# A change to a kernel

A Trainium2 kernel in Tile. Each change is traced through the code before it is run; then its result is given, and at the end why.

## The inputs

From the reference program:

~~~python
D_MODEL = 1024
BATCH = 1
SEQ = 512
DEPTH = 2
DEC_BATCH = 8
DEC_SEQ = 8
PAST_LEN = 4096
PAGE_SIZE = 128
N_MIXERS = 2
N_HGRN = (DEPTH + 1) // 2
N_S5 = DEPTH // 2
HG_HEAD_DIM = 128
HG_HEADS = D_MODEL // HG_HEAD_DIM
HG_QK_SCALE = HG_HEAD_DIM ** -0.5
CHUNK = 16
S5_GROUP = 16
S5_GROUPS = D_MODEL // S5_GROUP
S5_STATE = 64
D_FF = -(-8 * D_MODEL // (3 * 256)) * 256
PLE_DIM = 256
ALPHA = (2 * DEPTH) ** 0.25
BETA = (8 * DEPTH) ** -0.25
LN_EPS = 1e-5
RMS_EPS = 1e-6
kernel_name = 'hgrn2_s5_hybrid_decoder_step'
~~~

The reference program's inputs, by name, type and shape:

~~~text
x_prompt: float32 [1, 512, 1024]
x_sample: float32 [8, 8, 1024]
state_hgrn: float32 [1, 8, 8, 128, 128]
state_s5_re: float32 [1, 8, 64, 64]
state_s5_im: float32 [1, 8, 64, 64]
p_prompt: float32 [2, 1, 512, 256]
p_sample: float32 [2, 8, 8, 256]
hg_w_in: float32 [1, 1024, 4096]
hg_lower_bounds: float32 [1, 1024]
hg_gnorm_w: float32 [1, 128]
hg_w_out: float32 [1, 1024, 1024]
s5_a_re: float32 [1, 64, 64]
s5_a_im: float32 [1, 64, 64]
s5_b_re: float32 [1, 64, 64, 16]
s5_b_im: float32 [1, 64, 64, 16]
s5_c_re: float32 [1, 64, 16, 64]
s5_c_im: float32 [1, 64, 16, 64]
s5_d: float32 [1, 1024]
s5_log_step: float32 [1, 64]
s5_w_glu: float32 [1, 1024, 2048]
ln_mix_w: float32 [2, 1024]
ln_mix_b: float32 [2, 1024]
ffn_w_gate_up: float32 [2, 1024, 5632]
ffn_w_down: float32 [2, 2816, 1024]
ln_ffn_w: float32 [2, 1024]
ln_ffn_b: float32 [2, 1024]
ple_w_proj: float32 [2, 256, 1024]
ple_w_gate: float32 [2, 1024, 1024]
ple_norm_w: float32 [2, 1024]
~~~

## The kernel

This version passes the check below. Parts that the changes do not touch are left out, as marked.

~~~python
import math
from contextlib import ExitStack, contextmanager
import concourse.bass as bass
import concourse.tile as tile
from concourse import mybir
from concourse._compat import with_exitstack
FP32 = mybir.dt.float32
FP32R = mybir.dt.float32r
BF16 = mybir.dt.bfloat16
U32 = mybir.dt.uint32
ACT = mybir.ActivationFunctionType
OP = mybir.AluOpType
D = 1024
KD = D // 128
T = 576
NB = 288
NP = 512
H = 8
DFF = 2816
NF = DFF // 128
CHUNKS = [list(range(0, 8)), list(range(8, 16)), list(range(16, 22))]
ALPHA = 4.0 ** 0.25
QK = 128 ** -0.5
LN_EPS = 1e-5
RMS_EPS = 1e-6
NG = 64
BLOCKS = [[(0, 224), (512, 576)], [(224, 512)]]
KA = 28
R_W = 5
R_RAW = 2
LOAD_MM = 12
SPLIT_MM = 5
SCAN_STEPS = 14
OCT = 4
LNEXP = "natural_log_exp_and_others"
def weight_order():
    o = []
    for h in range(H):
        if h % 2 == 0:
            for k in range(KD):
                for c in range(2):
                    o.append(("hg_w_in", 0, k, 2 * D + h * 128 + c * 128))
        for part in (1, 0, 3):
            for k in range(KD):
                o.append(("hg_w_in", 0, k, part * D + h * 128))
    for m in range(KD):
        for k in range(KD):
            o.append(("hg_w_out", 0, k, m * 128))
    for i in range(2):
        if i == 1:
            for m in range(KD):
                for part in range(2):
                    for k in range(KD):
                        o.append(("s5_w_glu", 0, k, part * D + m * 128))
        for kind, c, f in ffn_order():
            if kind == "up":
                for part in range(2):
                    for k in range(KD):
                        o.append(("ffn_w_gate_up", i, k, part * DFF + f * 128))
            else:
                for m in range(KD):
                    for k in CHUNKS[c]:
                        o.append(("ffn_w_down", i, k, m * 128))
        if i == 0:
            o += ple_proj_order(0)
        for m in range(KD):
            for k in range(KD):
                o.append(("ple_w_gate", i, k, m * 128))
        if i == 0:
            o += ple_proj_order(1)
    return o
def ple_proj_order(i):
    return [("ple_w_proj", i, k, m * 128) for m in range(KD) for k in range(2)]
def ffn_order():
    out = []
    for c, fs in enumerate(CHUNKS):
        for j, f in enumerate(fs):
            out.append(("up", c, f))
            if j == 0 and c:
                out.append(("down", c - 1, None))
    out.append(("down", len(CHUNKS) - 1, None))
    return out
N_SLOTS = len(weight_order()) // 8
@with_exitstack
def hybrid_decoder_kernel(ctx: ExitStack, tc: tile.TileContext, a: dict):
    nc = tc.nc
    ctx.enter_context(tc.manual_schedule())
    const = ctx.enter_context(tc.tile_pool(name="const", bufs=1))
    xp = ctx.enter_context(tc.tile_pool(name="xp", bufs=1))
    wp = ctx.enter_context(tc.tile_pool(name="wp", bufs=1))
    psum = ctx.enter_context(tc.tile_pool(name="psum", bufs=1, space=bass.MemoryType.PSUM))
    def bank(tag, bufs):
        return psum.tile([128, 512], FP32, tag=tag, name=tag, bufs=bufs)
    def mm_bank():
        return bank("mm", 4)
    def tr_bank():
        return bank("tr", 2)
    cst = const.tile([128, 352], FP32, name="cst")
    nc.sync.dma_start(cst, a["cst"])
    ident = cst[:, 0:128]
    vmask = cst[:, 128:136]
    idpat = cst[:, 136:152]
    gnw = cst[:, 152:153]
    vec = const.tile([128, 11, KD], FP32, name="vec")
    nc.sync.dma_start(vec, a["vec"])
    eps = const.tile([128, 4], FP32, name="eps")
    nc.vector.memset(eps[:, 0:1], LN_EPS)
# ... lines 108 to 110 left out
    EPS_LN, EPS_RMS, ONE, ZERO = (eps[:, i:i + 1] for i in range(4))
    ones = {}
    for n in (128, 512, 1024):
        ones[n] = const.tile([128, 128], FP32, name=f"ones{n}")
        nc.vector.memset(ones[n], 1.0 / n)
    sgn = const.tile([128, 2], FP32, name="sgn")
# ... lines 117 to 120 left out
    SGN, NSG = sgn[:, 0:1], sgn[:, 1:2]
    xf_t = xp.tile([128, KD * T], FP32, name="xf")
    xf = xf_t.rearrange("p (b k c) -> p b k c", b=2, k=KD)
    xfh = xf_t.rearrange("p (k c) -> p k c", k=KD)
    XH, XL = {}, {}
    def block_tiles(kind, dtype, tiles, blk):
        tiles[blk] = XS[0].tile([128, KD, NB], dtype, tag=f"{kind}{blk}", name=f"{kind}{blk}")
        return tiles[blk]
    XS = []
    def act(out, in_, func, bias=None, scale=1.0):
        nc.scalar.activation(out, in_, func, bias=ZERO if bias is None else bias, scale=scale)
    def copy(out, in_):
        nc.scalar.activation(out, in_, ACT.Copy)
    def tt(out, x, y, op, eng=None):
        (eng or nc.vector).tensor_tensor(out, x, y, op=op)
    def stt(out, x, s, y, op0, op1):
        nc.vector.scalar_tensor_tensor(out, x, s, y, op0=op0, op1=op1)
    def f32(ap):
        return ap.bitcast(FP32)
# ... lines 140 to 143 left out
    def w_dma():
        i = st["dma"]
        if i >= N_SLOTS:
            return
        st["dma"] += 1
        raw_t[i] = wp.tile([128, 1024], FP32, tag="wraw", name="wraw", bufs=R_RAW)
        st["queue"].dma_start(raw_t[i], a["w"][i])
        loaded[i] = st["t"]
    def w_conv(force=False):
# ... lines 153 to 163 left out
        pool, _, bufs, _ = rings[n]
# ... lines 165 to 168 left out
        hi_t[i] = pool.tile([128, 1024], FP32R, tag="whi" + n, name="whi", bufs=bufs)
        lo_t[i] = pool.tile([128, 1024], FP32R, tag="wlo" + n, name="wlo", bufs=bufs)
# ... lines 171 to 174 left out
        return True
    def passed(n):
        st["t"] += n
        w_conv()
    @contextmanager
    def more_weights(bufs, limit):
        with tc.tile_pool(name="wx", bufs=bufs) as pool:
            rings["ext"] = [pool, bufs, bufs, limit]
            yield
            assert pos["freed"] >= limit
            del rings["ext"]
    pos = {"i": 0, "freed": 0}
    def take(n):
        p = pos["i"]
        pos["i"] += n
        return p
    def w_ap(p, width=128):
        s, o = divmod(p, 8)
        while s not in hi_t:
            w_conv(True)
        return hi_t[s][:, o * 128:o * 128 + width], lo_t[s][:, o * 128:o * 128 + width]
    def free_to(p):
        while (pos["freed"] + 1) * 8 <= p:
            n = owner.pop(pos["freed"])
            pos["freed"] += 1
            rings[n][1] += 1
    def mm3(out, whi, wlo, rhi, rlo, start, stop):
        nc.tensor.matmul(out, whi, rhi, start=start, stop=False)
        nc.tensor.matmul(out, whi, rlo, start=False, stop=False)
        nc.tensor.matmul(out, wlo, rhi, start=False, stop=stop)
        passed(1)
    def unit(out, p, ks, rh, rl, blk, first=True, last=True):
        n = len(ks)
        for j, k in enumerate(ks):
            hi, lo = w_ap(p + j)
            mm3(out, hi, lo, rh(k, blk), rl(k, blk), first and j == 0, last and j == n - 1)
            yield
    later, tails, slow = [], {}, []
    def after(n, blk, fn):
        later.append([n, blk, fn])
    def tick():
        for it in list(later):
            it[0] -= 1
            if it[0] <= 0:
                later.remove(it)
                it[2]()
        for b in list(tails):
            step(tails[b])
    def settle(blk):
        for it in list(later):
            if it[1] == blk:
                later.remove(it)
                it[2]()
        if blk in tails:
            run(tails.pop(blk))
    def go(g):
        for n, _ in enumerate(g):
            if n % 2:
                tick()
    def run(g):
        for _ in g:
            pass
    def step(g, n=1):
        for _ in range(n):
            if next(g, StopIteration) is StopIteration:
                return False
        return True
    def cols(blk):
        return slice(blk * NB, blk * NB + NB)
    def x_hi(k, blk):
        return XH[blk][:, k, :]
    def x_lo(k, blk):
        return XL[blk][:, k, :]
    class LayerNorm:
        def __init__(self, pool, blk, w, b, permute):
            self.pool, self.blk, self.w, self.b, self.permute = pool, blk, w, b, permute
            self.cs = None
        def t(self, tag, bufs=2):
            return self.pool.tile([128, NB], FP32, tag=tag, name=tag, bufs=bufs)
        def y(self, m):
            return xf[:, self.blk, m, :]
# ... lines 256 to 269 left out
        def start(self):
            tails[self.blk] = self.tail()
            step(tails[self.blk])
        def tail(self):
            ps = bank("o", 1)
            nc.tensor.matmul(ps[:, :NB], ones[512], self.s4, start=True, stop=True)
# ... lines 276 to 323 left out
        def rest(self, m):
            hi = XH[self.blk][:, m, :]
            tt(XL[self.blk][:, m, :], self.y(m), f32(hi), OP.subtract, nc.gpsimd if m % 2 else None)
    def hgrn():
        es = ExitStack()
        hp = es.enter_context(tc.tile_pool(name="hp", bufs=1))
# ... lines 330 to 332 left out
        for l in (16, 32, 64, 128):
            segm[l] = hp.tile([128, T], BF16, name=f"seg{l}")
# ... lines 335 to 338 left out
        for i in range(2):
            t1 = hp.tile([128, 4, 128], FP32, name=f"att{i}")
            nc.gpsimd.memset(t1, 0.0)
            att_sb.append(t1)
            t2 = hp.tile([128, 64], FP32, name=f"ats{i}")
            nc.gpsimd.memset(t2, 0.0)
            ats_sb.append(t2)
        lbt = hp.tile([128, 5, KD], FP32, name="lbt")
# ... lines 347 to 353 left out
        def t576(tag, bufs=1):
            return hp.tile([128, T], FP32, tag=tag, name=tag, bufs=bufs)
        V = {}
        hd = {}
        def two_units(p, ks=range(KD)):
            pss = []
            for blk in range(2):
                ps = mm_bank()
                pss.append(ps)
                yield from unit(ps[:, :NB], p, list(ks), lambda k, b: xhih[:, k, cols(b)],
                                lambda k, b: xloh[:, k, cols(b)], blk)
            free_to(p + 8)
            hd["ps"] = pss
        def proj(h):
            if h % 2 == 0:
                p = take(16)
                V[h // 2] = hp.tile([128, 5, 256], FP32, tag="V", name="V", bufs=2)
# ... lines 371 to 386 left out
            L = t576("L")
# ... lines 388 to 398 left out
            qg = hp.tile([128, 2, T], FP32, tag="qg", name="qg", bufs=2)
# ... lines 400 to 408 left out
            KL = hp.tile([128, 768], FP32, tag="KL", name="KL")
# ... lines 410 to 421 left out
            QH, KH = t576("QH"), t576("KH")
            QL = hp.tile([128, 768], FP32, tag="QL", name="QL")
# ... lines 424 to 451 left out
            S0 = hp.tile([128, 8, 128], FP32, tag="S0", name="S0", bufs=2)
# ... lines 453 to 455 left out
        def scan(h):
# ... lines 457 to 459 left out
            kT = hp.tile([128, 5, 128], FP32, tag="kT", name="kT")
# ... lines 461 to 488 left out
            S = hp.tile([128, 4, 128], FP32, tag="S", name="S")
# ... lines 490 to 494 left out
            vm = hp.tile([128, 8, 128], FP32, tag="vm", name="vm")
# ... lines 496 to 515 left out
            So = hp.tile([128, 8, 128], FP32, tag="So", name="So")
# ... lines 517 to 552 left out
        XS.append(ctx.enter_context(tc.tile_pool(name="xs", bufs=1, side="right")))
        for b in range(2):
            block_tiles("xh", FP32R, XH, b)
            block_tiles("xl", FP32R, XL, b)
# ... lines 557 to 559 left out
    def split_head(m):
        for b in range(2):
            n = 0
            for t0, t1 in BLOCKS[b]:
                o, c = xfh[:, m, t0:t1], slice(n, n + t1 - t0)
                n += t1 - t0
                copy(XH[b][:, m, c], o)
                tt(XL[b][:, m, c], o, f32(XH[b][:, m, c]), OP.subtract)
    def residual(m, blk, ps):
        y = xf[:, blk, m, :]
        stt(y, y, ALPHA, ps, OP.mult, OP.add)
    norm_pool = []
    def open_norm(w, b, permute):
        cm = tc.tile_pool(name="lnp", bufs=2, side="right")
        norm_pool.append(cm)
        pool = cm.__enter__()
        return [LayerNorm(pool, blk, w, b, permute) for blk in range(2)]
    def close_norm():
        norm_pool.pop().__exit__(None, None, None)
# ... lines 579 to 581 left out
        held = []
# ... lines 583 to 591 left out
        for blk in range(2):
# ... lines 593 to 610 left out
    def ffn(i, first, background=None, before_norm=None):
        es = ExitStack()
        fp = es.enter_context(tc.tile_pool(name="fp", bufs=2))
# ... lines 614 to 616 left out
        def h_hi(f, blk):
            return hhi[f][:, cols(blk)]
        def h_lo(f, blk):
            return hlo[f][:, cols(blk)]
        def act_units(f, blk, psg, psu):
            c = cols(blk)
            if blk == 0:
                hhi[f] = fp.tile([128, T], FP32R, tag="hhi", name="hhi", bufs=10)
                hlo[f] = fp.tile([128, T], FP32R, tag="hlo", name="hlo", bufs=10)
            s = fp.tile([128, NB], FP32, tag="fs", name="fs", bufs=2)
            act(s, psg[:, :NB], ACT.Silu)
            tt(s, s, psu[:, :NB], OP.mult)
            copy(hhi[f][:, c], s)
            tt(hlo[f][:, c], s, f32(hhi[f][:, c]), OP.subtract)
        order = ffn_order()
        n = 0
        while n < len(order):
            kind, c, f = order[n]
            if kind == "up":
# ... lines 636 to 642 left out
                for blk in range(2):
                    if len(fs) > 1:
                        settle(blk)
                        if blk:
                            close_norm()
                    for j, ff in enumerate(fs):
                        psg = mm_bank()
                        go(unit(psg[:, :NB], p + 16 * j, list(range(KD)), x_hi, x_lo, blk))
                        psu = mm_bank()
                        go(unit(psu[:, :NB], p + 16 * j + 8, list(range(KD)), x_hi, x_lo, blk))
                        act_units(ff, blk, psg, psu)
                        if blk == 1:
                            free_to(p + 16 * j + 16)
                        step(bg, 2)
                if len(fs) > 1:
                    es2.close()
                    if background:
                        bg = background(es2)
            else:
                ks = CHUNKS[c]
                nk = len(ks)
                p = take(nk * KD)
                if c < len(CHUNKS) - 1:
                    for m in range(KD):
                        for blk in range(2):
                            ps = mm_bank()
                            go(unit(ps[:, :NB], p + m * nk, ks, h_hi, h_lo, blk))
                            y = xf[:, blk, m, :]
                            if c == 0:
                                residual(m, blk, ps[:, :NB])
                            else:
                                tt(y, y, ps[:, :NB], OP.add)
                            step(bg, 2)
                        free_to(p + m * nk + nk)
                else:
                    split = before_norm() if before_norm else None
                    ln = open_norm(5 + 2 * i, 6 + 2 * i, i == 0)
                    for blk in range(2):
                        for m in range(KD):
                            ps = mm_bank()
                            go(unit(ps[:, :NB], p + m * nk, ks, h_hi, h_lo, blk))
                            if blk == 1:
                                free_to(p + m * nk + nk)
                            y = xf[:, blk, m, :]
                            tt(y, y, ps[:, :NB], OP.add)
                            ln[blk].added(m)
                        if blk == 0 and split:
                            split()
            n += 1
            if n == len(order) - 3:
                run(bg)
                es2.close()
                es2.enter_context(more_weights(2, (pos["i"] + 16 * 2 + len(CHUNKS[-1]) * KD) // 8))
        es2.close()
        es.close()
    def embeddings(i, pool):
        raw, hi, lo = ([pool.tile([128, T], d, name=f"p{n}{k}") for k in range(2)]
                       for n, d in (("raw", FP32), ("hi", FP32R), ("lo", FP32R)))
        for k in range(2):
            nc.gpsimd.dma_start(raw[k], a["p"][i][:, k, :])
        def split():
            for k in range(2):
                copy(hi[k], raw[k])
                tt(lo[k], raw[k], f32(hi[k]), OP.subtract)
        return (hi, lo), split
    def ple_proj(pj, pin):
        hi, lo = pin
        p = take(16)
        for m in range(KD):
            for blk in range(2):
                ps = mm_bank()
                run(unit(ps[:, :NB], p + 2 * m, [0, 1], lambda k, b: hi[k][:, cols(b)],
                         lambda k, b: lo[k][:, cols(b)], blk))
                copy(pj[:, m, cols(blk)], ps[:, :NB])
                yield
            free_to(p + 2 * m + 2)
    def ple_proj_steps(pin, done):
        hi, lo = pin
        p = take(16)
        for m in range(KD):
            for blk in range(2):
                ps = mm_bank()
                for k in range(2):
                    wh, wl = w_ap(p + 2 * m + k)
                    h, l = hi[k][:, cols(blk)], lo[k][:, cols(blk)]
                    for n, (w, x) in enumerate(((wh, h), (wh, l), (wl, h))):
                        nc.tensor.matmul(ps[:, :NB], w, x, start=k + n == 0, stop=k == 1 and n == 2)
                        passed(1 / 3)
                        if k == 1 and n == 2:
                            done.append((ps, m, blk))
                        yield
            free_to(p + 2 * m + 2)
    def ple_gate(i, pj, pp, order, emit, second=None, beside=None):
        p = take(64)
        qs = [None, None]
        def gated(m, blk, ps):
            s = pp.tile([128, NB], FP32, tag="ps", name="ps", bufs=2)
            act(s, ps[:, :NB], ACT.Sigmoid)
            e = pj[:, m, cols(blk)]
            tt(e, e, s, OP.mult)
            if m == 0:
                qs[blk] = pp.tile([128, NB], FP32, tag="pq", name="pq", bufs=2)
                act(qs[blk], e, ACT.Square)
            else:
                sq = pp.tile([128, NB], FP32, tag="psq", name="psq", bufs=2)
                act(sq, e, ACT.Square)
                tt(qs[blk], qs[blk], sq, OP.add)
        def finish(blk):
            ps = tr_bank()
            nc.tensor.matmul(ps[:, :NB], ones[1024], qs[blk], start=True, stop=True)
            r = pp.tile([128, NB], FP32, tag="pr", name="pr", bufs=2)
            nc.scalar.preload_act_table_set(LNEXP)
            yield
            act(r, ps[:, :NB], ACT.Ln, bias=EPS_RMS)
            act(r, r, ACT.Exp, scale=-0.5)
            yield
            for m in range(KD):
                e = pj[:, m, cols(blk)]
                stt(e, e, vec[:, 9 + i, m:m + 1], r, OP.mult, OP.mult)
                tt(xf[:, blk, m, :], xf[:, blk, m, :], e, OP.add, nc.gpsimd if m % 2 else None)
                emit(m, blk)
                if m % 4 == 3:
                    yield
        def start(blk):
            tails[blk] = finish(blk)
            step(tails[blk])
        for blk, m in order:
            if m == 0:
                settle(blk)
                if blk:
                    close_norm()
                    if second:
                        second()
            ps = mm_bank()
            g = unit(ps[:, :NB], p + 8 * m, list(range(KD)), x_hi, x_lo, blk)
            if beside and (blk, m) == order[-1]:
                for n, _ in enumerate(g):
                    beside(n)
            else:
                go(g)
            if blk == 1:
                free_to(p + 8 * m + 8)
            gated(m, blk, ps)
            if (blk, m) == (0, KD - 1):
                after(3, 2, lambda: start(0))
        return start
    zw_d = nc.dram_tensor("zw_scratch", (128, NG, 128), FP32).ap()
    mg_d = nc.dram_tensor("mg_scratch", (128, NG, 128), FP32).ap()
    cl_d = nc.dram_tensor("cl_scratch", (128, NG, 128), FP32).ap()
    wt_d = nc.dram_tensor("wt_scratch", (8 * NG, 128), FP32).ap()
    u_d = nc.dram_tensor("u_scratch", (2, NG, 16, 8, 36), FP32).ap()
    y_d = nc.dram_tensor("y_scratch", (2, NG, 16, 8, 36), FP32).ap()
    lam8 = const.tile([128, 2, NG], FP32, name="lam8")
    ZL = const.tile([128, NG, 10], FP32, name="zl")
    def s5_prep(es):
        sp = es.enter_context(tc.tile_pool(name="sp", bufs=1))
        return s5_prep_steps(sp)
    def s5_prep_steps(sp):
        def s64(name):
            return sp.tile([128, NG], FP32, name=name)
        par = sp.tile([128, 3, NG], FP32, name="par")
        nc.gpsimd.dma_start(par, a["s5p"])
        are, aim = par[:, 0], par[:, 1]
        V = nc.vector
# ... lines 807 to 813 left out
        MAGIC = 12582912.0
# ... lines 815 to 828 left out
        lr = sp.tile([128, 9, NG], FP32, name="lr")
        li = sp.tile([128, 9, NG], FP32, name="li")
# ... lines 831 to 869 left out
        V.tensor_scalar(c1, cr, NSG, None, op0=OP.mult)
        V.tensor_scalar(c2, ci, -1.0, None, op0=OP.mult)
        yield
        wri = sp.tile([128, 8, NG], FP32, tag="big", name="wri", bufs=2)
# ... lines 874 to 878 left out
        ps = tr_bank()
# ... lines 880 to 882 left out
        wts = sp.tile([128, 4, 128], FP32, tag="big", name="wts", bufs=2)
# ... lines 884 to 886 left out
        zt = sp.tile([16, 112], FP32, name="zt")
# ... lines 888 to 892 left out
        sd = sp.tile([128, 16], FP32, name="sd")
        nc.gpsimd.dma_start(sd, a["s5d"])
        bst = []
        for j in range(3):
            t = sp.tile([128, 5, 16], FP32, name=f"bst{j}")
# ... lines 898 to 901 left out
        def load(b):
            bc = sp.tile([128, 4, 4, 16], FP32, tag="bc", name="bc", bufs=2)
            nc.sync.dma_start(bc, a["s5bc"][:, b])
            wr = sp.tile([128, 4, 2, 64], FP32, tag="wr", name="wr", bufs=2)
            nc.sync.dma_start(wr, bass.AP(tensor=wt_d.tensor, offset=wt_d.offset + 4 * b * 128,
                                          ap=[[NG * 128, 8], [0, 16], [1, 512]]))
            bt = sp.tile([128, 4, 2, 64], FP32, tag="bT", name="bT", bufs=2)
            sbt = a["s5bt"]
            nc.sync.dma_start(bt, bass.AP(tensor=sbt.tensor, offset=sbt.offset + b * 512,
                                          ap=[[0, 8], [NG * 128, 16], [1, 512]]))
            ld[b] = bc, wr, bt
        def coeffs(b):
            bc, wr, bt = ld[b]
            g = slice(4 * b, 4 * b + 4)
            t = sp.tile([128, 4, 16], FP32, tag="bt", name="bt")
            bs = bst[b % 3]
# ... lines 918 to 920 left out
            cl = sp.tile([128, 4, 9, 16], FP32, tag="cl", name="cl", bufs=3)
            ct = sp.tile([128, 4, 9, 16], FP32, tag="big", name="ct", bufs=2)
            sh = [128, 4, 9, 16]
            for dst, x, y in ((cl, bc[:, 2], lr), (ct, bc[:, 3], li)):
                tt(dst, x[:, :, None, :].to_broadcast(sh),
                   y[:, :, g].rearrange("p t g -> p g t")[:, :, :, None].to_broadcast(sh), OP.mult)
            tt(cl, cl, ct, OP.add)
            nc.gpsimd.dma_start(cl_d[:, g, :].rearrange("p g (t c) -> p g t c", t=8), cl[:, :, 1:9, :])
            cls[b] = cl
        def inputs(b):
            bc, wr, bt = ld.pop(b)
            g = slice(4 * b, 4 * b + 4)
            zw = sp.tile([128, 4, 2, 64], FP32, tag="zw", name="zw", bufs=1)
            z2 = sp.tile([128, 4, 2, 64], FP32, tag="big", name="z2", bufs=2)
            tt(zw, wr[:, :, 0:1, :].to_broadcast([128, 4, 2, 64]), bt, OP.mult)
            tt(z2[:, :, 0], wr[:, :, 1], bt[:, :, 1], OP.mult)
            tt(z2[:, :, 1], wr[:, :, 1], bt[:, :, 0], OP.mult)
            tt(zw[:, :, 0], zw[:, :, 0], z2[:, :, 0], OP.subtract)
            stt(zw[:, :, 1], zw[:, :, 1], -1.0, z2[:, :, 1], OP.mult, OP.subtract)
            nc.gpsimd.dma_start(zw_d[:, g, :], zw.rearrange("p g r k -> p g (r k)"))
        def lag_kernels(b):
            cl = cls.pop(b)
            half, bb = divmod(b, 8)
            if bb == 0:
                kt[half] = sp.tile([128, 8, 128], FP32, name="kt", tag="kt", bufs=2)
            ps = tr_bank()
            bf = bst[b % 3].rearrange("p g c -> p (g c)")
            for j in range(4):
                nc.tensor.matmul(ps[32 * j:32 * j + 32, 0:128], bf[:, 16 * j:16 * j + 32],
                                 cl[:, j, 0:8, :].rearrange("p t c -> p (t c)"), start=True, stop=True)
            copy(kt[half][:, bb, :], ps[:, 0:128])
            stt(kt[half][:, bb, 0:16], idpat, sd[:, b:b + 1], kt[half][:, bb, 0:16], OP.mult, OP.add)
        def toeplitz(half, s, j):
            dst = mg_d[16 * s:16 * s + 16].rearrange("c (b j) k -> c b j k", j=4)
            nc.gpsimd.dma_start(dst[:, half * 8:half * 8 + 8, j, 16 * s:128],
                                kt[half][32 * j:32 * j + 16, :, 0:128 - 16 * s])
        todo = []
        for i in range(18):
            if i < 16:
                load(i)
                yield
            if i >= 2:
# ... lines 963 to 971 left out
            for _ in range(4):
                if todo:
                    toeplitz(*todo.pop(0))
        while todo:
            toeplitz(*todo.pop(0))
            if len(todo) % 4 == 0:
                yield
    U, HS = {}, {}
    def chunk_tiles(kind, tiles, blk):
        t = block_tiles(kind, FP32, {}, blk)
        tiles[blk] = t.rearrange("p k c -> p (k c)").rearrange("p (g k) -> p g k", k=36)
    def s5_emit(m, blk):
        nc.sync.dma_start(u_d[blk, 8 * m:8 * m + 8].rearrange("g c s k -> (g c) (s k)"), xf[:, blk, m, :])
        if m == KD - 1:
            chunk_tiles("xh", U, blk)
            for g in (slice(0, 32), slice(32, 64)):
                for s in range(8):
                    nc.sync.dma_start(U[blk][16 * s:16 * s + 16, g],
                                      u_d[blk, g, :, s, :].rearrange("g c k -> c g k"))
    def products(w, o, x):
        ps = mm_bank()
        xo = x[:, 8 * o:8 * o + 8, :].rearrange("p g k -> p (g k)")
        for j in range(8):
            c = slice(36 * j, min(36 * j + 64, NB))
            for r in (0, 64):
                nc.tensor.matmul(ps[r:r + 64, c], w[:, j, r:r + 64], xo[:, c], start=True, stop=True)
                passed(0.2)
        return ps[:, :NB].rearrange("p (g k) -> p g k", k=36)
    def octet(pool, src, o, tag, bufs, eng=None):
        t = pool.tile([128, 8, 128], FP32, tag=tag, name=tag, bufs=bufs)
        (eng or nc.sync).dma_start(t, src[:, 8 * o:8 * o + 8, :])
        return t
    def z_part(blk, o, zw):
        v = products(zw, o, U[blk])
        g = slice(8 * o, 8 * o + 8)
        if blk == 0:
            copy(HS[0][:, g, 1:KA], v[:, :, 0:KA - 1])
            copy(ZL[:, g, 0:9], v[:, :, KA - 1:36])
        else:
            copy(HS[1][:, g, 1:36], v[:, :, 0:35])
            copy(ZL[:, g, 9:10], v[:, :, 35:36])
    def lag_part(blk, o, mg):
        v = products(mg, o, U[blk])
        copy(U[blk][:, 8 * o:8 * o + 8, :], v)
    def out_part(blk, o, cl, pool):
        v = products(cl, o, HS[blk])
        y = U[blk][:, 8 * o:8 * o + 8, :]
        tt(y, y, v, OP.add)
        if o % 4 == 0:
            stage["y"] = pool.tile([128, 32, 36], FP32, tag="yo", name="yo", bufs=2)
        act(stage["y"][:, 8 * (o % 4):8 * (o % 4) + 8, :], y, ACT.Gelu_apprx_tanh)
        if o % 4 == 3:
            g = slice(8 * (o - 3), 8 * (o + 1))
            for t in range(8):
                nc.scalar.dma_start(y_d[blk, g, :, t, :].rearrange("g c k -> c g k"),
                                    stage["y"][16 * t:16 * t + 16])
    stage = {}
    def y_load(blk, m, pool):
        yt = pool.tile([128, NB], FP32, tag="yt", name="yt", bufs=3)
        nc.sync.dma_start(yt, y_d[blk, 8 * m:8 * m + 8].rearrange("g c s k -> (g c) (s k)"))
        if m == 0:
            block_tiles("xh", FP32R, XH, blk)
            block_tiles("xl", FP32R, XL, blk)
        copy(XH[blk][:, m, :], yt)
        tt(XL[blk][:, m, :], yt, f32(XH[blk][:, m, :]), OP.subtract)
    def chunk_state(j):
        return HS[0][:, :, j] if j < KA else HS[1][:, :, j - KA]
    def advance(out, hj, z, n=None, pool=const):
        def b(t):
            return t if n is None else t[:, :, None].to_broadcast([128, NG, n])
        sh = [128, NG] if n is None else [128, NG, n]
        m = pool.tile(sh, FP32, tag="am" + str(n), name="am", bufs=1 if n else 2)
        c = pool.tile(sh, FP32, tag="ac" + str(n), name="ac", bufs=1 if n else 2)
        lrb, lib = b(lam8[:, 0]), b(lam8[:, 1])
        tt(m, hj, lrb, OP.mult)
        tt(c[0:64], hj[64:128], lib[64:128], OP.mult)
        tt(c[64:128], hj[0:64], lib[0:64], OP.mult)
        tt(m, m, z, OP.add)
        tt(out, m, c, OP.add)
    def chunk_scan(j0, j1):
        for j in range(j0, j1):
            advance(chunk_state(j + 1), chunk_state(j), ZL[:, :, 0] if j + 1 == KA else chunk_state(j + 1))
            yield
    def layer0_to_1():
        right = ExitStack()
        pins = []
        def before_norm():
            pool = right.enter_context(tc.tile_pool(name="p0", bufs=1, side="right"))
            pin, split = embeddings(0, pool)
            pins.append(pin)
            return split
        ffn(0, 4, s5_prep, before_norm)
        left = ExitStack()
        pp = left.enter_context(tc.tile_pool(name="pp0", bufs=1))
        pj = pp.tile([128, KD, T], FP32, name="pj")
        for _ in ple_proj(pj, pins[0]):
            tick()
        s5 = {}
        def second():
            right.close()
            st.update(queue=nc.gpsimd, limit=(pos["i"] + 16) // 8)
            zp = right.enter_context(tc.tile_pool(name="zp", bufs=1, side="right"))
            s5["zw"] = [octet(zp, zw_d, o, "zw", 8, nc.gpsimd) for o in range(8)]
            s5["zp"] = zp
            s5["pin"], split = embeddings(1, zp)
            after(24, 1, split)
        def z_first(n):
            if n == 0:
                settle(0)
                chunk_tiles("xl", HS, 0)
                nc.vector.memset(HS[0][:, :, 0:1], 0.0)
            z_part(0, n, s5["zw"][n])
        with more_weights(3, (pos["i"] + 64) // 8):
            start = ple_gate(0, pj, pp, [(b, m) for b in range(2) for m in range(KD)], s5_emit, second, z_first)
        st.update(lo=nc.gpsimd, limit=N_SLOTS)
        chunk_tiles("xl", HS, 1)
        op = right.enter_context(tc.tile_pool(name="op", bufs=1, side="right"))
        def octets(pool, src, bufs, eng):
            t = [octet(pool, src, o, "oct", bufs, nc.sync) for o in range(bufs)]
            yield
            for o in range(8):
                yield t[o]
                if o + bufs < 8:
                    t.append(octet(pool, src, o + bufs, "oct", bufs, eng))
        mg = octets(op, mg_d, OCT, nc.scalar)
        next(mg)
        done = []
        tail = ple_proj_steps(s5["pin"], done)
        step(tail, 12)
        start(1)
        settle(1)
        for o in range(8):
            lag_part(0, o, next(mg))
        run(mg)
        cl = octets(op, cl_d, OCT, nc.scalar)
        next(cl)
        run(chunk_scan(1, KA))
        left.close()
        pj1 = left.enter_context(tc.tile_pool(name="pp1", bufs=1)).tile([128, KD, T], FP32, name="pj1")
        work = ExitStack()
        wk = work.enter_context(tc.tile_pool(name="wk", bufs=1))
        h0 = wk.tile([128, NG, 8], FP32, tag="h", name="h0")
        nc.gpsimd.dma_start(h0, a["h0"])
        nc.vector.tensor_scalar(HS[0][:, :, KA:36], h0, NSG, None, op0=OP.mult)
        def more(n):
            step(tail, n)
            while done:
                ps, m, blk = done.pop(0)
                copy(pj1[:, m, cols(blk)], ps[:, :NB])
        def outputs(blk, cl):
            for o in range(8):
                out_part(blk, o, next(cl), wk)
                yield
            for m in range(KD):
                y_load(blk, m, wk)
                yield
        more(0)
        while step(tail):
            more(0)
        more(0)
        for o in range(8):
            z_part(1, o, s5["zw"][o])
        scan = chunk_scan(KA, 63)
        out = outputs(0, cl)
        for _ in range(8):
            next(out)
            step(scan)
        run(cl)
        mg = octets(op, mg_d, OCT, nc.scalar)
        next(mg)
        so = wk.tile([128, NG, 8], FP32, tag="h", name="so")
        advance(so, HS[0][:, :, KA:36], ZL[:, :, 1:9], 8, wk)
        nc.vector.tensor_scalar(so, so, NSG, None, op0=OP.mult)
        nc.gpsimd.dma_start(a["s5s"], so)
        step(scan, 5)
        for o in range(8):
            lag_part(1, o, next(mg))
        run(mg)
        right.close()
        for _ in out:
            step(scan)
        cl = octets(work.enter_context(tc.tile_pool(name="ob", bufs=1)), cl_d, 3, nc.sync)
        next(cl)
        po = wk.tile([128, NG], FP32, name="po")
        def last_states():
            yield from scan
            advance(po, chunk_state(63), ZL[:, :, 9])
            nc.vector.tensor_scalar(po, po, NSG, None, op0=OP.mult)
            nc.gpsimd.dma_start(a["s5o"], po)
            yield
        tails["scan"] = last_states()
        ln = open_norm(3, 4, False)
        gp = work.enter_context(tc.tile_pool(name="gp", bufs=1))
        p0 = take(128)
        with more_weights(3, (p0 + 128) // 8):
            for blk, m in [(b, m) for h in (0, 4) for b in range(2) for m in range(h, h + 4)]:
                p = p0 + 16 * m
                if (blk, m) == (0, 3):
                    settle("scan")
                    st.update(queue=nc.sync, lo=nc.vector)
                    out = outputs(1, cl)
                pss = []
                for n in range(2):
                    pss.append(mm_bank())
                    g = unit(pss[n][:, :NB], p + 8 * n, list(range(KD)), x_hi, x_lo, blk)
                    if (blk, m) == (0, 3):
                        for k, _ in enumerate(g):
                            if k % 2:
                                next(out)
                    else:
                        go(g)
                psv, psg = pss
                if blk == 1:
                    free_to(p + 16)
                if (blk, m) == (0, 3):
                    run(out)
                s = gp.tile([128, NB], FP32, tag="gs", name="gs", bufs=3)
                act(s, psg[:, :NB], ACT.Sigmoid)
                tt(s, s, psv[:, :NB], OP.mult)
                residual(m, blk, s)
                ln[blk].added(m)
        work.close()
        return left, pj1
    def y_emit(m, blk):
        nc.sync.dma_start(a["y"][:, m, blk * NB:blk * NB + NB], xf[:, blk, m, :])
    xq = ExitStack()
    xqp = xq.enter_context(tc.tile_pool(name="xq", bufs=1, side="right"))
    xhih = xqp.tile([128, KD, T], FP32R, name="xhi")
    xloh = xqp.tile([128, KD, T], FP32R, name="xlo")
    for k in range(KD):
        nc.sync.dma_start(xfh[:, k, :], a["xt"][:, k, :])
        if k == 3:
            for _ in range(R_RAW):
                w_dma()
    for k in range(KD):
        copy(xhih[:, k, :], xfh[:, k, :])
        tt(xloh[:, k, :], xfh[:, k, :], f32(xhih[:, k, :]), OP.subtract)
        if k == 3:
            w_conv(True)
            w_conv(True)
    while st["conv"] < R_W:
        w_conv(True)
    mix_out()
    left, pj = layer0_to_1()
    ffn(1, 3)
    pp = left.enter_context(tc.tile_pool(name="pp2", bufs=1))
    with more_weights(3, (pos["i"] + 64) // 8):
        start = ple_gate(1, pj, pp, [(b, m) for b in range(2) for m in range(KD)], y_emit)
    start(1)
    settle(0)
    settle(1)
    left.close()
_OUTS = [
    ("y", (128, KD, T)),
    ("hgp", (H, 128, 128)),
    ("hgs", (H, 128, 8, 128)),
    ("s5o", (128, NG)),
    ("s5s", (128, NG, 8)),
]
def _order():
    return [t for b in BLOCKS for t0, t1 in b for t in range(t0, t1)]
def _layout(i):
    import numpy as np
    def arr(n):
        return np.asarray(i[n])
    c = np.ascontiguousarray
    z = {}
    order = weight_order()
    w = np.empty((N_SLOTS, 128, 8, 128), np.float32)
    src = {n: arr(n) for n in ("hg_w_in", "hg_w_out", "s5_w_glu", "ffn_w_gate_up", "ffn_w_down", "ple_w_proj",
                               "ple_w_gate")}
    for j, (n, l, k, col) in enumerate(order):
        w[j // 8, :, j % 8, :] = src[n][l, k * 128:k * 128 + 128, col:col + 128]
    z["w"] = w.reshape(N_SLOTS, 128, 1024)
    def tokens(p, s):
        return np.concatenate([p.reshape(NP, -1), s.reshape(64, -1)], 0)
    def feat(x):
        return x.T.reshape(-1, 128, T).transpose(1, 0, 2)
    def perm(x):
        sh = x.shape[:-1]
        return x[..., _order()].reshape(*sh, 2, 36, 8).swapaxes(-1, -2).reshape(*sh, T)
    z["xt"] = c(feat(tokens(arr("x_prompt"), arr("x_sample"))))
    pp, ps = arr("p_prompt"), arr("p_sample")
    z["p"] = c(np.stack([perm(feat(tokens(pp[l], ps[l]))) for l in range(2)]))
    def cols(v):
        return v.reshape(KD, 128).T
    vs = [arr("hg_lower_bounds")[0]]
# ... lines 1259 to 1277 left out
    def rip(re, im):
        return np.concatenate([re, im], 0)
    are, aim = arr("s5_a_re")[0].T, arr("s5_a_im")[0].T
# ... lines 1281 to 1293 left out
def _unlayout(r):
    import numpy as np
    y = np.empty((T, D), np.float32)
    y[_order()] = np.asarray(r["y"]).reshape(128, KD, 2, 8, 36).transpose(2, 4, 3, 1, 0).reshape(T, D)
    c = np.ascontiguousarray
    hgs = np.asarray(r["hgs"]).transpose(2, 0, 1, 3)
    o, s = np.asarray(r["s5o"]), np.asarray(r["s5s"])
    return (c(y[:NP])[None], c(y[NP:]).reshape(8, 8, D), c(r["hgp"])[None, None],
            c(o[:64].T)[None, None], c(o[64:].T)[None, None],
            c(hgs)[None], c(s[:64].transpose(2, 1, 0))[None], c(s[64:].transpose(2, 1, 0))[None])
def kernel(**inputs):
# ... lines 1305 to 1310 left out
    for n, v in ins.items():
        aps[n] = nc.dram_tensor(f"in_{n}_dram", v.shape, mybir.dt.from_np(v.dtype), kind="ExternalInput").ap()
        arrays[f"in_{n}_dram"] = v
    for n, shape in _OUTS:
        aps[n] = nc.dram_tensor(f"out_{n}_dram", shape, FP32, kind="ExternalOutput").ap()
# ... lines 1316 to 1320 left out
~~~

## The check

Each version is built for the chip and then run in the instruction-level simulator with its race detector on. The run must end, and the outputs must be finite and agree with the reference within bounds. A version can fail by a data race, a semaphore race, a deadlock, NaN or inf, wrong values, a read of memory that it has not written, or a refusal by the build. The simulator fills memory that was never written with NaN and refuses most reads of bytes that still belong to an earlier tile. Tile gives a tile its slot at its first write; tiles of one tag take their slots in the order in which the code first writes them, while other ready work may be reordered; a deadlock over slots is found when the kernel is built.

## Change 1, to the kernel above

~~~diff
--- before.py
+++ after.py
@@ -31,7 +31,7 @@
 LOAD_MM = 12
 SPLIT_MM = 5
 SCAN_STEPS = 14
-OCT = 4
+OCT = 5
 LNEXP = "natural_log_exp_and_others"
 def weight_order():
     o = []
@@ -716,23 +716,7 @@
                 copy(pj[:, m, cols(blk)], ps[:, :NB])
                 yield
             free_to(p + 2 * m + 2)
-    def ple_proj_steps(pin, done):
-        hi, lo = pin
-        p = take(16)
-        for m in range(KD):
-            for blk in range(2):
-                ps = mm_bank()
-                for k in range(2):
-                    wh, wl = w_ap(p + 2 * m + k)
-                    h, l = hi[k][:, cols(blk)], lo[k][:, cols(blk)]
-                    for n, (w, x) in enumerate(((wh, h), (wh, l), (wl, h))):
-                        nc.tensor.matmul(ps[:, :NB], w, x, start=k + n == 0, stop=k == 1 and n == 2)
-                        passed(1 / 3)
-                        if k == 1 and n == 2:
-                            done.append((ps, m, blk))
-                        yield
-            free_to(p + 2 * m + 2)
-    def ple_gate(i, pj, pp, order, emit, second=None, beside=None):
+    def ple_gate(i, pj, pp, order, emit, second=None):
         p = take(64)
         qs = [None, None]
         def gated(m, blk, ps):
@@ -774,12 +758,7 @@
                     if second:
                         second()
             ps = mm_bank()
-            g = unit(ps[:, :NB], p + 8 * m, list(range(KD)), x_hi, x_lo, blk)
-            if beside and (blk, m) == order[-1]:
-                for n, _ in enumerate(g):
-                    beside(n)
-            else:
-                go(g)
+            go(unit(ps[:, :NB], p + 8 * m, list(range(KD)), x_hi, x_lo, blk))
             if blk == 1:
                 free_to(p + 8 * m + 8)
             gated(m, blk, ps)
@@ -982,12 +961,12 @@
         tiles[blk] = t.rearrange("p k c -> p (k c)").rearrange("p (g k) -> p g k", k=36)
     def s5_emit(m, blk):
         nc.sync.dma_start(u_d[blk, 8 * m:8 * m + 8].rearrange("g c s k -> (g c) (s k)"), xf[:, blk, m, :])
-        if m == KD - 1:
+        if m == 5:
             chunk_tiles("xh", U, blk)
-            for g in (slice(0, 32), slice(32, 64)):
-                for s in range(8):
-                    nc.sync.dma_start(U[blk][16 * s:16 * s + 16, g],
-                                      u_d[blk, g, :, s, :].rearrange("g c k -> c g k"))
+        if m in (5, 7):
+            g = slice(0, 32) if m == 5 else slice(32, 64)
+            for s in range(8):
+                nc.sync.dma_start(U[blk][16 * s:16 * s + 16, g], u_d[blk, g, :, s, :].rearrange("g c k -> c g k"))
     def products(w, o, x):
         ps = mm_bank()
         xo = x[:, 8 * o:8 * o + 8, :].rearrange("p g k -> p (g k)")
@@ -1013,12 +992,12 @@
     def lag_part(blk, o, mg):
         v = products(mg, o, U[blk])
         copy(U[blk][:, 8 * o:8 * o + 8, :], v)
-    def out_part(blk, o, cl, pool):
+    def out_part(blk, o, cl, y_tile):
         v = products(cl, o, HS[blk])
         y = U[blk][:, 8 * o:8 * o + 8, :]
         tt(y, y, v, OP.add)
         if o % 4 == 0:
-            stage["y"] = pool.tile([128, 32, 36], FP32, tag="yo", name="yo", bufs=2)
+            stage["y"] = y_tile()
         act(stage["y"][:, 8 * (o % 4):8 * (o % 4) + 8, :], y, ACT.Gelu_apprx_tanh)
         if o % 4 == 3:
             g = slice(8 * (o - 3), 8 * (o + 1))
@@ -1027,8 +1006,9 @@
                                     stage["y"][16 * t:16 * t + 16])
     stage = {}
     def y_load(blk, m, pool):
-        yt = pool.tile([128, NB], FP32, tag="yt", name="yt", bufs=3)
+        yt = pool.tile([128, NB], FP32, tag="yt", name="yt", bufs=4)
         nc.sync.dma_start(yt, y_d[blk, 8 * m:8 * m + 8].rearrange("g c s k -> (g c) (s k)"))
+        yield
         if m == 0:
             block_tiles("xh", FP32R, XH, blk)
             block_tiles("xl", FP32R, XL, blk)
@@ -1036,12 +1016,11 @@
         tt(XL[blk][:, m, :], yt, f32(XH[blk][:, m, :]), OP.subtract)
     def chunk_state(j):
         return HS[0][:, :, j] if j < KA else HS[1][:, :, j - KA]
-    def advance(out, hj, z, n=None, pool=const):
+    def advance(out, hj, z, n=None, work=None):
         def b(t):
             return t if n is None else t[:, :, None].to_broadcast([128, NG, n])
         sh = [128, NG] if n is None else [128, NG, n]
-        m = pool.tile(sh, FP32, tag="am" + str(n), name="am", bufs=1 if n else 2)
-        c = pool.tile(sh, FP32, tag="ac" + str(n), name="ac", bufs=1 if n else 2)
+        m, c = work or [const.tile(sh, FP32, tag=t, name=t, bufs=2) for t in ("am", "ac")]
         lrb, lib = b(lam8[:, 0]), b(lam8[:, 1])
         tt(m, hj, lrb, OP.mult)
         tt(c[0:64], hj[64:128], lib[64:128], OP.mult)
@@ -1075,83 +1054,69 @@
             s5["zp"] = zp
             s5["pin"], split = embeddings(1, zp)
             after(24, 1, split)
-        def z_first(n):
-            if n == 0:
-                settle(0)
-                chunk_tiles("xl", HS, 0)
-                nc.vector.memset(HS[0][:, :, 0:1], 0.0)
-            z_part(0, n, s5["zw"][n])
         with more_weights(3, (pos["i"] + 64) // 8):
-            start = ple_gate(0, pj, pp, [(b, m) for b in range(2) for m in range(KD)], s5_emit, second, z_first)
+            start = ple_gate(0, pj, pp, [(b, m) for b in range(2) for m in range(KD)], s5_emit, second)
         st.update(lo=nc.gpsimd, limit=N_SLOTS)
-        chunk_tiles("xl", HS, 1)
         op = right.enter_context(tc.tile_pool(name="op", bufs=1, side="right"))
-        def octets(pool, src, bufs, eng):
-            t = [octet(pool, src, o, "oct", bufs, nc.sync) for o in range(bufs)]
-            yield
-            for o in range(8):
-                yield t[o]
-                if o + bufs < 8:
-                    t.append(octet(pool, src, o + bufs, "oct", bufs, eng))
-        mg = octets(op, mg_d, OCT, nc.scalar)
-        next(mg)
-        done = []
-        tail = ple_proj_steps(s5["pin"], done)
-        step(tail, 12)
-        start(1)
-        settle(1)
+        uses = [(src, o) for src in (mg_d, cl_d, mg_d) for o in range(8)]
+        ring = []
+        def load(eng):
+            if len(ring) < len(uses):
+                ring.append(octet(op, *uses[len(ring)], "oct", OCT, eng))
+        def used(part, blk, n, *args):
+            part(blk, n % 8, ring[n], *args)
+            load(nc.scalar)
+        for _ in range(OCT):
+            load(nc.sync)
+        settle(0)
+        for b in range(2):
+            chunk_tiles("xl", HS, b)
+        nc.vector.memset(HS[0][:, :, 0:1], 0.0)
         for o in range(8):
-            lag_part(0, o, next(mg))
-        run(mg)
-        cl = octets(op, cl_d, OCT, nc.scalar)
-        next(cl)
-        run(chunk_scan(1, KA))
+            z_part(0, o, s5["zw"][o])
+            if o == 1:
+                start(1)
+                settle(1)
+        scan = chunk_scan(1, KA)
+        for o in range(8):
+            used(lag_part, 0, o)
         left.close()
         pj1 = left.enter_context(tc.tile_pool(name="pp1", bufs=1)).tile([128, KD, T], FP32, name="pj1")
         work = ExitStack()
         wk = work.enter_context(tc.tile_pool(name="wk", bufs=1))
-        h0 = wk.tile([128, NG, 8], FP32, tag="h", name="h0")
+        def y_tile():
+            return wk.tile([128, 32, 36], FP32, tag="yo", name="yo", bufs=2)
+        def samples(*n):
+            t = y_tile().rearrange("p g k -> p (g k)")
+            return [t[:, 8 * NG * i:8 * NG * (i + 1)].rearrange("p (g k) -> p g k", k=8) for i in n]
+        h0, = samples(0)
         nc.gpsimd.dma_start(h0, a["h0"])
         nc.vector.tensor_scalar(HS[0][:, :, KA:36], h0, NSG, None, op0=OP.mult)
-        def more(n):
-            step(tail, n)
-            while done:
-                ps, m, blk = done.pop(0)
-                copy(pj1[:, m, cols(blk)], ps[:, :NB])
-        def outputs(blk, cl):
-            for o in range(8):
-                out_part(blk, o, next(cl), wk)
-                yield
-            for m in range(KD):
-                y_load(blk, m, wk)
-                yield
-        more(0)
-        while step(tail):
-            more(0)
-        more(0)
+        run(scan)
+        tmp = samples(0, 1)
+        so, = samples(0)
+        advance(so, HS[0][:, :, KA:36], ZL[:, :, 1:9], 8, tmp)
+        nc.vector.tensor_scalar(so, so, NSG, None, op0=OP.mult)
+        nc.gpsimd.dma_start(a["s5s"], so)
+        run(ple_proj(pj1, s5["pin"]))
         for o in range(8):
             z_part(1, o, s5["zw"][o])
         scan = chunk_scan(KA, 63)
-        out = outputs(0, cl)
-        for _ in range(8):
-            next(out)
+        for o in range(8):
+            used(out_part, 0, 8 + o, y_tile)
             step(scan)
-        run(cl)
-        mg = octets(op, mg_d, OCT, nc.scalar)
-        next(mg)
-        so = wk.tile([128, NG, 8], FP32, tag="h", name="so")
-        advance(so, HS[0][:, :, KA:36], ZL[:, :, 1:9], 8, wk)
-        nc.vector.tensor_scalar(so, so, NSG, None, op0=OP.mult)
-        nc.gpsimd.dma_start(a["s5s"], so)
-        step(scan, 5)
+            if o == 6:
+                y_loads = [y_load(0, m, wk) for m in range(KD)]
+                for m in range(4):
+                    step(y_loads[m])
         for o in range(8):
-            lag_part(1, o, next(mg))
-        run(mg)
+            used(lag_part, 1, 16 + o)
+            run(y_loads[o])
+            step(scan)
+            if o < 4:
+                step(y_loads[o + 4])
         right.close()
-        for _ in out:
-            step(scan)
-        cl = octets(work.enter_context(tc.tile_pool(name="ob", bufs=1)), cl_d, 3, nc.sync)
-        next(cl)
+        late = work.enter_context(tc.tile_pool(name="late", bufs=1))
         po = wk.tile([128, NG], FP32, name="po")
         def last_states():
             yield from scan
@@ -1159,6 +1124,16 @@
             nc.vector.tensor_scalar(po, po, NSG, None, op0=OP.mult)
             nc.gpsimd.dma_start(a["s5o"], po)
             yield
+        def outputs():
+            t = [octet(late, cl_d, o, "cl", 3) for o in range(3)]
+            for o in range(8):
+                out_part(1, o, t[o], y_tile)
+                if o + 3 < 8:
+                    t.append(octet(late, cl_d, o + 3, "cl", 3))
+                yield
+            for m in range(KD):
+                run(y_load(1, m, wk))
+                yield
         tails["scan"] = last_states()
         ln = open_norm(3, 4, False)
         gp = work.enter_context(tc.tile_pool(name="gp", bufs=1))
@@ -1169,7 +1144,7 @@
                 if (blk, m) == (0, 3):
                     settle("scan")
                     st.update(queue=nc.sync, lo=nc.vector)
-                    out = outputs(1, cl)
+                    out = outputs()
                 pss = []
                 for n in range(2):
                     pss.append(mm_bank())
~~~

### Trace

1. Hunks in order.
 - `OCT` 4→5: tag "oct" in pool `op`.
 - `ple_proj_steps` removed; `ple_gate` loses `beside`, so its last unit runs under `go`.
 - `s5_emit`: `U` is made at m=5 and loaded in two halves, at m=5 and m=7.
 - `out_part` takes `y_tile`; `y_load` becomes a generator with one yield, tag "yt" bufs 3→4.
 - `advance` takes scratch `work`, else tags "am"/"ac" in `const`.
 - `layer0_to_1`: one 24-entry octet ring; all z parts after the gate; h0, scratch and so taken from "yo" tiles; `ple_proj` for pj1; y loads of block 0 spread over the lag loop; pool `late` replaces `ob`.

2. Could the early half of U read rows of `u_d` that are not written yet? `s5_emit(m)` writes groups 8m..8m+7. At m=5, groups 0..47 have been issued and the load takes 0..31. At m=7 all 64 have been issued and it takes 32..63. The reads follow the writes in the code as DRAM accesses on the same tensor, so Tile orders them. `chunk_tiles("xh", U, blk)` takes tag xh0 or xh1 from the gate's XH. `start(0)` is queued only after unit (0,7), and `start(1)` comes after `ple_gate` returns, so the old tile's readers are all emitted.

3. Is `finish(0)` complete before z_part(0,0) reads U[0]? `after(3, 2, ...)` fires on the third tick of block 1. Each unit has 8 steps and ticks on odd n, 4 ticks a unit, 32 over the block. `settle(0)` then runs whatever remains. The embedding split at 24 ticks also fires within those 32, and `settle(1)` would take it otherwise. Both are covered before use.

4. Does removing `beside` disturb the weights? The gate still takes 64 and frees through p+64, so `assert pos["freed"] >= limit` holds. After it `take(16)` happens in `ple_proj`, called before `take(128)`; `weight_order` places `ple_proj_order(1)` right after the first gate and before `s5_w_glu`. The positions match.

5. Ring. `uses` is mg 0..7, cl 0..7, mg 0..7. Five loads come first. `used(n)` emits the reader of ring[n], then load n+5, which takes the slot of tile n.
 - n=0: the load of entry 5 follows lag 0.
 - n=8: out_part(0,0) gets ring[8], which is cl octet 0; entry 13 (cl 5) follows.
 - n=18: entry 23 is loaded; n=19..23 load nothing, since len(ring)=24.
 Each index exists before use, and each recycled slot's reader is already in the code, so no slot waits on a later instruction.

6. Order on U[0], HS and ZL. All z_part(0,o) read U[0] before the lag loop overwrites it. HS[0] column 0 is memset, columns 1..27 come from z, 28..35 from h0·NSG, all ahead of out_part(0), which reads 0..35. `run(scan)` covers j=1..27; the last trip writes HS[1][:,:,0] using ZL column 0. HS[1] columns 1..35 then come from z_part(1). The second scan starts at j=28, reading HS[1] columns 0 and 1, both written. U[1] is read by z_part(1) before lag_part(1), and its loads were emitted in `settle(1)` at o==1.

7. Is XL[1] still needed when HS[1] takes tag xl1? Its last readers are the gate's block 1 units, already emitted; the first write to HS[1] is in `run(scan)`. HS[0] likewise follows block 0's units.

8. "yo" with two slots: tile 0 is h0, tile 1 scratch, tile 2 so, tiles 3 and 4 block 0's output stages, 5 and 6 block 1's. A tile holds 32·36=1152 floats; `samples(0, 1)` uses 0..511 and 512..1023. h0's last reader is the `tensor_scalar` ahead of so's first write. First writes go m (tile 1), then so (tile 2), matching slot order. Tile 3 follows the scratch's last read; tile 4 waits for the `s5s` DMA, emitted earlier. Both halves of c are written before `tt(out, m, c, ...)`. The vector operands keep the half-partition pattern: both inputs start at 64 or both at 0. So no read meets unwritten bytes.

9. y loads of block 0. At o=6, loads 0..3 read groups 0..31 of y_d, stored at o=3. Loads 4..7 are issued in the lag loop, after the store at o=7 of groups 32..63. Four "yt" slots hold loads 0..3; `run(y_loads[0])` emits the reader before `step(y_loads[4])`. At o=7, load 7 was issued at o=3. XH[0] then replaces U[0] and XL[0] replaces HS[0]: does anything later read those? The remaining scan uses HS[1] only, and so is already computed. Closed.

10. Block 1. By `settle("scan")` at (0,3) the second scan is finished: 35 trips, 8 in the out loop, 8 in the lag loop, 19 in `last_states`, then po. Only then does `outputs()` read HS[1]. The `late` loads keep three slots; octet o+3 is requested after out_part(o). y_load(1,m) follows both stores. During the two GLU units at most two "mm" banks stay held, leaving two for out_part, so the banks still rotate.

11. Space. `op` grows by 4096 bytes. wk loses "h", "am8" and "ac8" (3·2048=6144) and gains one "yt" (1152), so the phase with pp1, wk and op shrinks by 896 bytes. While pp0 is still open, `op` (20480) opens after the gate's wx pool, three pairs of 8192 =24576, has closed; what coexisted with zp and pp0 earlier was larger. `late` equals the former `ob`. It fits.

12. Engine order. The gpsimd queue's `s5s` store waits for vector work that depends only on earlier PE and Scalar instructions. `ple_proj` copies into pj1 on Scalar after pp0's last readers, emitted in `settle(1)`. GpSimd touches no PSUM in the new lines. `w_conv` is partly unseen, but its forced call in `w_ap` needs only slots freed by `free_to`. The Trainium skill, on DMA ordering, says a dependent DMA must wait on the earlier one's semaphore; Tile supplies that for u_d and y_d.

13. Weighing: no fault was met. The riskiest new access is XL[0] overwriting HS[0] inside the lag loop while the scan is unfinished; `scan = chunk_scan(KA, 63)` touches HS[1] alone, which closes it. Next is the two-slot sharing of "yo", closed by first-write order. The forecast is a pass, with residual doubt over the unseen `w_conv` lines.

Verdict before the run: it passes the check (chance of passing: 84 in 100).

### Result

The version passed the check.

## Why change 1 passed

A near version deadlocked:

~~~text
DeadlockException: Deadlock detected!
Tile yt_11055 (needed by I-11056, InstDMACopy from kernel.py::1010) is waiting for a slot of tag 'yt' (without tag= or offset=, a tile's tag is its name) of pool 'wk' (bufs=4); all of that tag's slots are held by yt_10980, yt_10982, yt_10984, yt_10986.
Tile xl0_11045 (needed by I-11047, InstTensorTensor from kernel.py::135) is waiting for a slot of tag 'xl0' (without tag= or offset=, a tile's tag is its name) of pool 'xs' (bufs=1); all of that tag's slots are held by xl0_9902.
If the tiles on a line above must be live at the same time, raise bufs= for their tag or give some of them another tag.
  line 1289, in kernel: with tile.TileContext(nc) as tc:
~~~

From that version to this one:

~~~diff
--- before.py
+++ after.py
@@ -1017,10 +1017,9 @@
     def chunk_state(j):
         return HS[0][:, :, j] if j < KA else HS[1][:, :, j - KA]
-    def advance(out, hj, z, n=None, pool=const):
+    def advance(out, hj, z, n=None, work=None):
         def b(t):
             return t if n is None else t[:, :, None].to_broadcast([128, NG, n])
         sh = [128, NG] if n is None else [128, NG, n]
-        m = pool.tile(sh, FP32, tag="am" + str(n), name="am", bufs=1 if n else 2)
-        c = pool.tile(sh, FP32, tag="ac" + str(n), name="ac", bufs=1 if n else 2)
+        m, c = work or [const.tile(sh, FP32, tag=t, name=t, bufs=2) for t in ("am", "ac")]
         lrb, lib = b(lam8[:, 0]), b(lam8[:, 1])
         tt(m, hj, lrb, OP.mult)
@@ -1088,8 +1087,16 @@
         def y_tile():
             return wk.tile([128, 32, 36], FP32, tag="yo", name="yo", bufs=2)
-        h0 = y_tile().rearrange("p g k -> p (g k)")[:, 0:8 * NG].rearrange("p (g k) -> p g k", k=8)
+        def samples(*n):
+            t = y_tile().rearrange("p g k -> p (g k)")
+            return [t[:, 8 * NG * i:8 * NG * (i + 1)].rearrange("p (g k) -> p g k", k=8) for i in n]
+        h0, = samples(0)
         nc.gpsimd.dma_start(h0, a["h0"])
         nc.vector.tensor_scalar(HS[0][:, :, KA:36], h0, NSG, None, op0=OP.mult)
         run(scan)
+        tmp = samples(0, 1)
+        so, = samples(0)
+        advance(so, HS[0][:, :, KA:36], ZL[:, :, 1:9], 8, tmp)
+        nc.vector.tensor_scalar(so, so, NSG, None, op0=OP.mult)
+        nc.gpsimd.dma_start(a["s5s"], so)
         run(ple_proj(pj1, s5["pin"]))
         for o in range(8):
@@ -1111,12 +1118,7 @@
         right.close()
         late = work.enter_context(tc.tile_pool(name="late", bufs=1))
-        so = late.tile([128, NG, 8], FP32, name="so")
         po = wk.tile([128, NG], FP32, name="po")
         def last_states():
             yield from scan
-            advance(so, HS[0][:, :, KA:36], ZL[:, :, 1:9], 8, late)
-            nc.vector.tensor_scalar(so, so, NSG, None, op0=OP.mult)
-            nc.gpsimd.dma_start(a["s5s"], so)
-            yield
             advance(po, chunk_state(63), ZL[:, :, 9])
             nc.vector.tensor_scalar(po, po, NSG, None, op0=OP.mult)
~~~

The tightest point is tag `xl0` of pool `xs`, with bufs=1. `HS[0]` is made by `chunk_tiles("xl", HS, b)` and shares that slot with the later `XL[0]`, first written by the `tt` in `y_load(0, 0, wk)`. Change 1 moves that write into the block 1 lag loop, through `run(y_loads[o])`.

With every engine held to the written order by `tc.manual_schedule()`, every vector reader of `HS[0]` must therefore stand earlier in the code. `advance(so, HS[0][:, :, KA:36], ...)` does, since it runs right after `run(scan)`. The block 0 `out_part` calls are also earlier, and `chunk_scan(KA, 63)` uses `HS[1]` only.

The near version kept that `advance` in `last_states()`, after `yield from scan`, so behind the lag loop. Its message shows the result: `xl0_11045`, needed by the InstTensorTensor I-11047, waits while `xl0_9902` holds the only slot. By the code these are likely `XL[0]` and `HS[0]`.

The blocked `tt` is also the last reader of the first y tile. Its `yt` slot stays held, and the load I-11056, likely `step(y_loads[4])`, waits for one of four slots.

The rule, from the message and the check's account of Tile: a tile cannot take a slot until every reader of the tile that holds it is done, so a reader left later in the code can deadlock the build. Before change 1, the `so` computation stood ahead of the first `y_load`, which protected it.

On a chip. No chip run of this version is shown, and a pass in the simulator leaves that open.

The trace in hindsight. Step 9 decided it: it asked whether anything later reads `HS[0]` once `XL[0]` replaces it, and closed with "so is already computed". Step 13 named the same access as the riskiest. The near run shows the failure when that fact is absent.

Step 12 is false where it says the `s5s` store's vector work "depends only on earlier PE and Scalar instructions". `advance` reads `HS[0][:, :, KA:36]`, which a vector `tensor_scalar` fills from `h0`, loaded by `nc.gpsimd.dma_start(h0, a["h0"])`. That DMA is earlier, so the order still holds.

Recounted and right: 24 ring entries, 35 scan trips, 1152 floats in a "yo" tile, net −896 bytes. The pass settles the doubt left over `w_conv`.

To carry over. When a change moves the first write of a tile earlier and its tag has one slot, list every reader of the tile now holding that slot, including readers inside generators run later, and check that each stands before the new write.
